# A change to a kernel

A Trainium2 kernel in raw Bass. Each change is traced through the code before it is run; then its result is given, and at the end why.

## The inputs

From the reference program:

~~~python
D_MODEL = 1024
BATCH = 1
SEQ = 512
DEPTH = 1
DEC_BATCH = 8
DEC_SEQ = 8
PAST_LEN = 4096
PAGE_SIZE = 128
HEAD_DIM = 64
N_HEADS_DIFF = 4
DIFF_V_DIM = 2 * HEAD_DIM
N_HEADS_DIL = 8
DIL_PAIRS = ((128, 1), (512, 4), (2048, 16))
WINDOW_MAX = 2048
Q_BLOCK = 128
D_FF = -(-8 * D_MODEL // (3 * 256)) * 256
ROPE_THETA = 10000.0
NORM_EPS = 1e-6
SUBLN_EPS = 1e-5
Q_A_COLS = N_HEADS_DIFF * 2 * HEAD_DIM
V_A_COLS = N_HEADS_DIFF * DIFF_V_DIM
QKV_B_COLS = N_HEADS_DIL * HEAD_DIM
QKV_COLS = 2 * Q_A_COLS + V_A_COLS + 3 * QKV_B_COLS
MIX_WIDTH = V_A_COLS + QKV_B_COLS
SPLIT_POINTS = (Q_A_COLS, 2 * Q_A_COLS, 2 * Q_A_COLS + V_A_COLS,
                2 * Q_A_COLS + V_A_COLS + QKV_B_COLS, 2 * Q_A_COLS + V_A_COLS + 2 * QKV_B_COLS)
SCALE = HEAD_DIM ** -0.5
kernel_name = "hymba_diff_dilated_decode_step"
_drawn_inputs = setup_inputs
def setup_inputs(seed: int = 0) -> dict:
    key = jax.random.key(seed)
    ks = jax.random.split(key, 24)
    f32 = jnp.float32
    n_pages = PAST_LEN // PAGE_SIZE
    n_pool = (5 * DEC_BATCH * n_pages + 3) // 4
    w_buf = min(WINDOW_MAX, PAST_LEN)
    def nrm(k, shape, scale=1.0):
        return scale * jax.random.normal(k, shape, f32)
    page_table = jax.random.permutation(ks[4], n_pool)[:DEC_BATCH * n_pages].reshape(DEC_BATCH, n_pages).astype(jnp.int32)
    return {
        "x_prompt": nrm(ks[0], (BATCH, SEQ, D_MODEL)),
        "x_sample": nrm(ks[1], (DEC_BATCH, DEC_SEQ, D_MODEL)),
        "cache_k_diff": nrm(ks[2], (DEPTH, n_pool, PAGE_SIZE, N_HEADS_DIFF, 2 * HEAD_DIM)),
        "cache_v_diff": nrm(ks[3], (DEPTH, n_pool, PAGE_SIZE, N_HEADS_DIFF, DIFF_V_DIM)),
        "page_table": page_table,
        "state_k_win": nrm(ks[5], (DEPTH, DEC_BATCH, w_buf, N_HEADS_DIL, HEAD_DIM)),
        "state_v_win": nrm(ks[6], (DEPTH, DEC_BATCH, w_buf, N_HEADS_DIL, HEAD_DIM)),
        "norm_attn_g": 1.0 + nrm(ks[7], (DEPTH, D_MODEL), 0.01),
        "w_in": nrm(ks[8], (DEPTH, D_MODEL, QKV_COLS), D_MODEL ** -0.5),
        "lambda_q1": nrm(ks[9], (DEPTH, HEAD_DIM), 0.1),
        "lambda_k1": nrm(ks[10], (DEPTH, HEAD_DIM), 0.1),
        "lambda_q2": nrm(ks[11], (DEPTH, HEAD_DIM), 0.1),
        "lambda_k2": nrm(ks[12], (DEPTH, HEAD_DIM), 0.1),
        "subln_g": 1.0 + nrm(ks[13], (DEPTH, DIFF_V_DIM), 0.01),
        "w_out": nrm(ks[14], (DEPTH, MIX_WIDTH, D_MODEL), MIX_WIDTH ** -0.5),
        "norm_ffn_g": 1.0 + nrm(ks[15], (DEPTH, D_MODEL), 0.01),
        "w_gate": nrm(ks[16], (DEPTH, D_MODEL, D_FF), D_MODEL ** -0.5),
        "w_up": nrm(ks[17], (DEPTH, D_MODEL, D_FF), D_MODEL ** -0.5),
        "w_down": nrm(ks[18], (DEPTH, D_FF, D_MODEL), D_FF ** -0.5),
        "norm_final_g": 1.0 + nrm(ks[19], (D_MODEL,), 0.01),
    }
def setup_inputs(seed=0):
    import zlib
    import numpy as np
    out = dict(_drawn_inputs(seed))
    spreads = {}
    factors = {'norm_attn_g': 5.638,
     'lambda_q1': 6.487,
     'lambda_k1': 8.0,
     'subln_g': 38.311,
     'norm_ffn_g': 32.178,
     'norm_final_g': 31.997,
     'lambda_q2': 8.0,
     'lambda_k2': 8.0}
    for name, (base, spread) in spreads.items():
        noise = np.random.default_rng([zlib.crc32(name.encode()), seed]).standard_normal(out[name].shape)
        drawn = base * np.exp(spread * noise) if base else spread * noise
        out[name] = __import__('jax').numpy.asarray(drawn.astype(out[name].dtype))
    for name, factor in factors.items():
        out[name] = (out[name] * factor).astype(out[name].dtype)
    return out
~~~

## The kernel

This version passes the check below. Parts that the changes do not touch are left out, as marked.

~~~python
import math
import numpy as np
import concourse.bass as bass
from concourse import mybir
F32 = mybir.dt.float32
F32R = mybir.dt.float32r
I32 = mybir.dt.int32
ALU = mybir.AluOpType
ACT = mybir.ActivationFunctionType
AX = mybir.AxisListType
ds = bass.ds
P = 128
D = 1024
KT = D // P
SEQ, DB, DT = 512, 8, 8
NS = DB * DT
NT = SEQ + NS
HALF = NT // 2
NBLK = 5
# ... lines 20 to 23 left out
FT = FF // P
# ... lines 25 to 28 left out
CW = 1408
# ... lines 30 to 80 left out
KSLOTS = sum(QUADS)
LAG = 8
SLOTS = KSLOTS + LAG + 1
# ... lines 84 to 97 left out
def has_v(t):
    return 0 <= t - LAG < KSLOTS
# ... lines 100 to 125 left out
    return n % 12 // 4
def tile_of(n):
    return 4 * (n // 12) + n % 4
def rope_no(n):
    return sum(kind_of(m) < 2 for m in range(n))
# ... lines 131 to 137 stand in the diff
    if t < 0:
        return PRE
    return min(PIECES, PRE + sum(SHARE[:t]) + -(-SHARE[t] * (i + 1) // 8))
def pieces(t, i):
    return range(upto(t, i - 1), upto(t, i))
# ... lines 143 to 151 left out
def x_order():
    out = []
    for t in range(SLOTS):
        for i in range(8):
            if i == 4 and has_v(t):
                out.append(("p", t))
            if i == 6 and has_v(t) and is_last(t - LAG):
                out.append(("m", t))
            if i == 6 and has_v(t - 1) and is_last(t - 1 - LAG):
                out.append(("o", item_of(t - 1 - LAG)[0]))
            for p in pieces(t, i):
                if p < OUT and p - ATTN in TURN_AT:
                    out.append(("h", TURN_AT.index(p - ATTN)))
    return {what: k for k, what in enumerate(out)}
def z_order():
    out = []
    for t in range(SLOTS):
# ... lines 169 to 199 left out
X_NO, Y_NO, Z_NO = x_order(), y_order(), z_order()
EXP_NO = {what: k for k, what in enumerate(w for t in range(SLOTS) for i in range(8) for w in exps_at(t, i))}
# ... lines 202 to 220 left out
PAIRS = FT // 2
BLOCK_OF = ((1, 0), (2, 3))
def product_no(n, j):
    if isinstance(n, int) and (n == 0 and j >= 2 or n == 1 and j < 2):
        return j + 3
    return n * 7 + (j + 1)
def form_no(order, n, form):
    if isinstance(n, int) and (n, form) in ((0, "S4"), (1, "A")):
        return 7 - n
    return n * 6 + (order.index(form) + 1)
HIGHS = ("A", "S2", "S3", "S1", "A22", "S4")
# ... lines 232 to 244 stand in the diff
    from contextlib import ExitStack
    ctx = ExitStack()
    with ctx:
        cursor = [(nc.sbuf_base + 63) // 64 * 64]
        def region(nbytes):
# ... lines 250 to 280 left out
        c_raw = at("c_raw", [P, 2, CW], W0)
        c_hi = [at("c_hi0", [P, CW], W0 + 16384, F32R), at("c_hi1", [P, CW], W0 + 27648, F32R)]
# ... lines 283 to 330 left out
        SB = region(4 * SCOLS)
# ... lines 332 to 348 left out
        t2, t1, t4, b22, t3 = (split_at(name, f0 + 9216 * n) for n, name in enumerate(("t2", "t1", "t4", "b22", "t3")))
# ... lines 350 to 367 left out
        p1 = at("p1", [P, 2, HALF], SB + 17664)
        assert SB + 17664 + 8 * HALF <= Q1 + 4096
        c_lo = [at("c_lo0", [P, CW], W0 + 22016, F32R), at("c_lo1", [P, CW], SB + 5376, F32R)]
# ... lines 371 to 415 left out
        S = ps[:, 2, :]
# ... lines 417 to 426 left out
        w_hi_done, w_lo_done, w_used, m_half = sem("w_hi_done"), sem("w_lo_done"), sem("w_used"), sem("m_half")
# ... lines 428 to 431 left out
        xn_done, xn_t, hhi_done, hlo_done = sem("xn_done"), sem("xn_t"), sem("hhi_done"), sem("hlo_done")
# ... lines 433 to 435 left out
        x_full, x_free, y_full, y_free = sem("x_full"), sem("x_free"), sem("y_full"), sem("y_free")
# ... lines 437 to 465 left out
        e_copied, e_t, e_added = sem("e_copied"), sem("e_t"), sem("e_added")
# ... lines 467 to 470 left out
        b1_high, b1_low = sem("b1_high"), sem("b1_low")
        t_sum, t_high, t_low = sem("t_sum"), sem("t_high"), sem("t_low")
        prod_done = sem("prod_done")
        p1_kept, u2_kept, p7_kept, u4_kept = sem("p1_kept"), sem("u2_kept"), sem("p7_kept"), sem("u4_kept")
# ... lines 475 to 481 left out
        w_up = ins["w_up"].rearrange("l (k p) c -> p (l k) c", p=P)
# ... lines 483 to 487 left out
        C_OUT, C_DOWN, C_ALL = 24, 32, 32 + 16
# ... lines 489 to 513 left out
        def _(sp):
# ... lines 515 to 550 left out
            def load_pair(n, par, i, w, at_first=False):
                if not at_first:
                    sp.wait_ge(form_low, form_no(LOWS, n - 2, "A22"))
                sp.dma_start(g_raw[:, par, :, :], w[:, :, ds(i * (2 * P), 2 * P)]).then_inc(raw_in[par], 16)
            def c_chunk(n, j, cols, src):
                sp.wait_ge(w_lo_done, n - 1)
                if n < C_DOWN + 2:
                    sp.wait_ge(form_low, form_no(LOWS, 2 * PAIRS - 2 + j, "A22"))
                sp.dma_start(c_raw[:, j, 0:cols * P].rearrange("p (k c) -> p k c", c=P), src).then_inc(w_landed[j], 16)
# ... lines 560 to 667 left out
            for t in range(SLOTS):
                for i in range(8):
# ... lines 670 to 675 left out
                    if i == 0 and has_v(t - 1) and t < KSLOTS:
                        load_values(t, 1)
                    if i == 6 and has_v(t) and t + 1 < KSLOTS:
# ... lines 679 to 683 left out
                        load_values(KSLOTS, 1)
                    if (t, i) == (KSLOTS - 1, 6):
                        load_values(KSLOTS + 1, 0)
                    if (t, i) == (KSLOTS, 0):
                        load_values(KSLOTS + 2, 1)
# ... lines 689 to 698 stand in the diff
                for par, w in enumerate((w_gate, w_up)):
                    load_pair(i * 2 + par, par, i, w)
                    for q in (2 * par, 2 * par + 1):
                        shift_window(name, b, q)
            with sp.Fori(1, DB + 1) as i:
                load_both(i, "v_win", i - 1)
            with sp.Fori(DB + 1, PAIRS) as i:
                load_both(i, "k_win", i - 4)
            def down_chunk(m, c):
                c_chunk(m * 2 + (C_DOWN + c), c, DOWN_K, w_down[:, c * DOWN_K:(c + 1) * DOWN_K, m * P:(m + 1) * P])
            for m in range(KT):
# ... lines 710 to 714 left out
                if m == 1:
                    sp.wait_ge(prod_done, product_no(2 * PAIRS - 1, 6))
# ... lines 717 to 731 left out
        def _(pool):
            def split(n):
                pool.wait_ge(w_hi_done, n + 1)
                nc.gpsimd.tensor_tensor(w_lo[:, n % 3, :], w_raw[:, n % 3, :],
                                        w_hi[:, n % 2, :].bitcast(F32), ALU.subtract).then_inc(w_lo_done, 1)
# ... lines 737 to 742 left out
            def out_split(n):
# ... lines 744 to 749 left out
                pool.wait_ge(w_hi_done, n + 1)
                cols = slice(m % 4 * P, m % 4 * P + P)
                nc.gpsimd.tensor_tensor(o_lo[:, n % 2, :].rearrange("p (k c) -> p k c", c=P), wo_sb[:, m // 4, :, cols],
                                        o_hi[n % 2][:, :].bitcast(F32).rearrange("p (k c) -> p k c", c=P), ALU.subtract)\
                    .then_inc(w_lo_done, 1)
            def main(p):
# ... lines 756 to 758 left out
                if p < OUT and p - ATTN in HEAD_SCALE_AT:
                    head_scale(HEAD_SCALE_AT.index(p - ATTN))
# ... lines 761 to 765 left out
            def c_split(n, j, width):
                pool.wait_ge(w_hi_done, n + 1)
                nc.gpsimd.tensor_tensor(c_lo[j][:, 0:width], c_raw[:, j, 0:width],
                                        c_hi[j][:, 0:width].bitcast(F32), ALU.subtract).then_inc(w_lo_done, 1)
# ... lines 770 to 772 left out
            split(0)
            for p in range(PRE):
                main(p)
            for t in range(SLOTS):
                for i in range(8):
# ... lines 778 to 784 stand in the diff
        def _(pe):
            def norm_transposes(u, blk):
                r = ROWS[blk]
                pe.wait_ge(xn_done, u + 1)
                if u < NBLK and blk >= 3:
                    pe.wait_ge(hlo_done, 2 * (u - 2))
                if u >= NBLK and 2 <= blk < 4:
                    pe.wait_ge(hhi_done, 2 * (u - 1))
                for kt in range(KT):
                    src = xn if u < NBLK else xn2
                    last = nc.tensor.transpose(norm_bank(u, blk, kt // 4)[:, (kt % 4) * P:(kt % 4) * P + r],
                                               src[0:r, u % 2, kt * P:(kt + 1) * P], ident[0:r, 0:r])
                last.then_inc(xn_t, 1)
            def project(n, j):
                c, kk = divmod(j, 4)
                if j == 0:
                    pe.wait_ge(w_lo_done, n + 1)
# ... lines 802 to 805 left out
                for k in (2 * kk, 2 * kk + 1):
                    w = slice(k * P, k * P + P)
                    for wt, act, at_first in ((w_hi[:, n % 2, w], h_hi, True), (w_hi[:, n % 2, w], h_lo, False),
                                              (w_lo[:, n % 3, w], h_hi, False)):
                        last = nc.tensor.matmul(M[c][:, 0:HALF], wt, act[:, k, c * HALF:(c + 1) * HALF],
                                                start=k == 0 and at_first, stop=k == KT - 1 and act is h_hi and not at_first)
# ... lines 812 to 864 left out
            def weigh(u):
# ... lines 866 to 871 left out
                cols = slice(qb * P, (qb + 1) * P)
                for c in range(2 if T >= 4 else 1):
                    for kb in range(qb + 1):
# ... lines 875 to 879 left out
                        else:
                            last = nc.tensor.matmul(Y[:, cols], weights_t, v_tok[:, kb, T * P:(T + 1) * P],
                                                    start=kb == 0, stop=kb == qb)
                last.then_inc(pv_done, 1)
            def turn_head(g):
# ... lines 885 to 888 left out
                pe.wait_ge(x_free, X_NO["h", g])
                for blk in range(4):
                    last = nc.tensor.transpose(X[:, blk * P:(blk + 1) * P], oT[:, g, blk * P:(blk + 1) * P], ident[:, :])
                last.then_inc(x_full, 1)
            def main(p):
# ... lines 894 to 904 left out
                elif p >= NORM:
# ... lines 906 to 910 left out
                    if step == 0 and 0 <= blk < 4:
                        norm_transposes(NBLK + blk, blk)
# ... lines 913 to 918 left out
                else:
# ... lines 920 to 929 left out
                    if e in TURN_AT:
                        turn_head(TURN_AT.index(e))
            def out_tile(m, kk):
                if kk == 0:
                    pe.wait_ge(w_lo_done, m + 25)
# ... lines 935 to 938 left out
                for k in (2 * kk, 2 * kk + 1):
                    w = slice(k * P, k * P + P)
                    if m == 0:
                        pe.wait_ge(x_free, X_NO["h", k] + 1)
                    for wt, act, at_first in ((o_hi[m % 2][:, w], mix_h, True), (o_hi[m % 2][:, w], mix_l, False),
                                              (o_lo[:, m % 2, w], mix_h, False)):
                        last = nc.tensor.matmul(M[m % 2], wt, act[:, k, :], start=k == 0 and at_first,
                                                stop=k == KT - 1 and act is mix_h and not at_first)
                if kk == 3:
                    last.then_inc(w_used, 1)
            def turn_back_prompt(m):
                pe.wait_ge(e_copied, m + 1)
                if m:
                    pe.wait_ge(e_added, m)
# ... lines 953 to 984 left out
            def turn_probs(t):
# ... lines 986 to 988 left out
                if X_NO["p", t]:
                    pe.wait_ge(x_free, X_NO["p", t])
# ... lines 991 to 993 left out
                last.then_inc(x_full, 1)
            def turn_new_probs(t):
                it = item_of(t - LAG)[0]
                pe.wait_ge(exp_done, EXP_NO[it, 8] + 1)
                pe.wait_ge(x_free, X_NO["m", t])
                nc.tensor.transpose(X[0:NS, 0:P], s_sb[:, mini0(it):mini0(it) + NS], ident[:, :]).then_inc(x_full, 1)
            def weigh_values(t, h):
# ... lines 1001 to 1003 left out
                pe.wait_ge(x_free, X_NO["p", t] + 1)
# ... lines 1005 to 1017 left out
            def weigh_new_values(t):
                it = item_of(t - LAG)[0]
                s = it // 4
                pe.wait_ge(x_free, X_NO["m", t] + 1)
# ... lines 1022 to 1033 left out
            FORMS = ((a_h[:, 0:4, :], a_l[:, 0:4, :], "A", b1_h[:, 0:4, :], b1_l[:, 0:4, :], None),
                     (a_h[:, 4:8, :], a_l[:, 4:8, :], "A", b1_h[:, 4:8, :], b1_l[:, 4:8, :], None),
                     (s2_h, s2_l, "S2", t2[0], t2[1], "T2"), (s3_h, s3_l, "S3", t3[0], t3[1], "T3"), (s1_h, s1_l, "S1", t1[0], t1[1], "T1"),
                     (a22_h, a22_l, "A22", t4[0], t4[1], "T4"), (s4_h, s4_l, "S4", b22[0], b22[1], "B22"))
            def multiply(n, par, j):
                w_h, w_l, form, act_h, act_l, act_form = FORMS[j]
# ... lines 1040 to 1046 stand in the diff
                    pe.wait_ge(p1_kept, n + 1)
                elif j == 4:
                    pe.wait_ge(u2_kept, n + 1)
                elif j == 5:
                    pe.wait_ge(p7_kept, n + 1)
                elif j == 6:
                    pe.wait_ge(u4_kept, n + 1)
                for k in range(4):
                    for wt, act, at_first in ((w_h, act_h, True), (w_h, act_l, False), (w_l, act_h, False)):
                        last = nc.tensor.matmul(ps[:, bank, 0:HALF], wt[:, k, :], act[:, k, :],
                                                start=j in (0, 1, 3) and k == 0 and at_first, stop=k == 3 and wt is w_l,
                                                skip_group_check=True)
                last.then_inc(prod_done, 1)
            def turn_output(it):
                pe.wait_ge(o_scaled, it + 1)
                pe.wait_ge(x_free, X_NO["o", it])
                nc.tensor.transpose(X[:, 0:P], o_row[:, :], ident[:, :]).then_inc(x_full, 1)
            pe.wait_ge(norm_in[0], 32)
            for blk in range(NBLK):
                norm_transposes(blk, blk)
# ... lines 1067 to 1070 left out
            for t in range(SLOTS):
                for i in range(8):
                    if i == 4 and has_v(t):
# ... lines 1074 to 1076 left out
                    if i == 6 and has_v(t) and is_last(t - LAG):
                        turn_new_probs(t)
                    if i == 6 and has_v(t - 1) and is_last(t - 1 - LAG):
# ... lines 1080 to 1084 left out
                    if i == 5 and has_v(t):
                        weigh_values(t, 0)
                    if i == 7 and has_v(t):
# ... lines 1088 to 1093 left out
                        pe.wait_ge(z_free[1], Z_NO["s", 4])
                        nc.tensor.matmul(Z[1][:, 0:4 * NS], ones[:, :], sub_sq_s[:, :, :].rearrange("p g t -> p (g t)"),
                                         start=True, stop=True).then_inc(z_full[1], 1)
                    if (t, i) == (KSLOTS + 5, 4):
                        pe.wait_ge(norm_s_done, 1)
# ... lines 1099 to 1108 stand in the diff
                    w = slice(k * P, k * P + P)
                    pair, odd = divmod(k0 + k, 2)
                    if split_now:
                        pe.wait_ge(alo_done, pair + 1)
                    for wt, low, at_first in ((c_hi, False, True), (c_hi, True, False), (c_lo, False, False)):
                        for c in range(2):
                            block = BLOCK_OF[odd][c]
                            last = nc.tensor.matmul(
# ... lines 1117 to 1119 left out
                                stop=stop and k == kts - 1 and wt is c_lo)
# ... lines 1121 to 1127 left out
                last.then_inc(m_done, 1)
            def turn_back(e, j, first=False):
                pe.wait_ge(e_copied, e + 1)
                if not first:
                    pe.wait_ge(e_added, e)
# ... lines 1133 to 1144 stand in the diff
            for j in range(2, 7):
                multiply(1, 1, j)
            def multiply_all(i):
                for par in range(2):
                    n = i * 2 + par
                    pe.wait_ge(a0_done if par else silu0_done, i)
                    multiply(n, par, 0)
                    pe.wait_ge(c11_done, n - 1)
                    multiply(n, par, 1)
                    multiply(n, par, 2)
                    pe.wait_ge(c21_done, n - 1)
                    for j in range(3, 7):
                        multiply(n, par, j)
            with pe.Fori(1, PAIRS) as i:
                multiply_all(i)
            def down_tile(m, j, first=False):
                if first:
                    pe.wait_ge(silu0_done, PAIRS)
                    pe.wait_ge(c11_done, 2 * PAIRS - 1)
                    if j:
                        pe.wait_ge(c21_done, 2 * PAIRS - 1)
                        pe.wait_ge(a0_done, PAIRS)
                else:
                    pe.wait_ge(e_copied, m + (KT - 1))
                product(m * 2 + C_DOWN, 0, DOWN_K, j, stop=False, split_now=first and j == 0)
                product(m * 2 + (C_DOWN + 1), 1, DOWN_K, j, start=False, k0=DOWN_K, split_now=first and j == 0)
# ... lines 1171 to 1173 left out
            with pe.Fori(0, 2) as i:
# ... lines 1175 to 1181 left out
            product(C_ALL - 2, 0, DOWN_K, 1, stop=False)
            turn_back(2 * KT - 2, 0)
            product(C_ALL - 1, 1, DOWN_K, 1, start=False, k0=DOWN_K)
            turn_back(2 * KT - 1, 1)
        @block.scalar
        def _(act):
# ... lines 1188 to 1196 left out
            def norm_hi(u, blk, h):
                r = ROWS[blk]
                act.wait_ge(xn_t, u + 1)
                for q in range(2):
                    nc.scalar.activation(h[:, 4 * q:4 * q + 4, blk * P:blk * P + r],
                                         norm_bank(u, blk, q).rearrange("p (k c) -> p k c", k=4)[:, :, 0:r], ACT.Copy)\
                        .then_inc(hhi_done, 1)
            def split_hi(n):
# ... lines 1205 to 1207 left out
                nc.scalar.activation(w_hi[:, n % 2, :], w_raw[:, n % 3, :], ACT.Copy).then_inc(w_hi_done, 1)
# ... lines 1209 to 1261 left out
            def main(p):
# ... lines 1263 to 1280 left out
                elif p >= NORM:
                    r = p - NORM
                    if r == 0:
                        act.wait_ge(e_added, KT)
                        act.wait_ge(scored, KSLOTS)
                    if r % 2 == 0 and r < 8:
                        blk = r // 2
                        act.wait_ge(sumsq_done, NBLK + blk)
                        norm_stats(NBLK + blk, blk)
                    if r % 2 == 0 and 2 <= r < 10:
                        norm_root(NBLK + (r - 2) // 2, (r - 2) // 2)
                    if r % 2 == 1 and 5 <= r < 13:
                        norm_hi(NBLK + (r - 5) // 2, (r - 5) // 2, h2)
                    if r == 12:
                        for kh in range(2):
                            k = slice(4 * kh, 4 * kh + 4)
                            nc.scalar.activation(b1_h[:, k, :], h2[:, k, 0:HALF], ACT.Copy).then_inc(b1_high, 1)
                elif p >= OUT:
                    m, kk = divmod(p - OUT, 4)
                    if p == OUT:
                        mix(KT - 1)
                    if m < KT - 1 and kk == 0:
# ... lines 1303 to 1305 left out
                else:
# ... lines 1307 to 1318 left out
                    if e in SQUARES_AT:
                        head_squares(SQUARES_AT.index(e))
                    if e in ROOT_AT:
                        w = ROOT_AT.index(e)
# ... lines 1323 to 1325 left out
                    if e - 1 in TURN_AT:
                        mix(TURN_AT.index(e - 1))
# ... lines 1328 to 1337 left out
            def mix(g):
                act.wait_ge(scores_done, 4 * g + 4)
                act.wait_ge(x_full, X_NO["h", g] + 1)
                nc.scalar.activation(mix_h[:, g, :], X, ACT.Copy, scale=g_sub8 if g < 4 else 1.0).then_inc(mix_hi, 1)
            def out_split_hi(n):
# ... lines 1343 to 1348 left out
                nc.scalar.activation(o_hi[n % 2][:, :].rearrange("p (k c) -> p k c", c=P),
                                     wo_sb[:, m // 4, :, m % 4 * P:m % 4 * P + P], ACT.Copy).then_inc(w_hi_done, 1)
# ... lines 1351 to 1373 left out
            def evac_probs(t):
                q = t - LAG
                act.wait_ge(x_full, X_NO["p", t] + 1)
# ... lines 1377 to 1379 left out
                nc.scalar.activation(pt_sb[r].rearrange("p m (k t) -> p k m t", k=4),
                                     X[r].rearrange("p (k m t) -> p k m t", k=4, t=DT), ACT.Copy).then_inc(x_free, 1)
                if t > KSLOTS and has_v(t + 2):
                    for k in range(pages_of(q + 2)):
                        place_values(act, q + 2, 4 + k, state_rows(sv, q + 2, 4 + k))
            def evac_new_probs(t):
                it = item_of(t - LAG)[0]
                act.wait_ge(x_full, X_NO["m", t] + 1)
                if it:
                    act.wait_ge(pv_items, it)
                nc.scalar.activation(ptm[:, :], X[0:NS, 0:P], ACT.Copy).then_inc(x_free, 1)
# ... lines 1391 to 1407 left out
            def high_a(n, par):
                act.wait_ge(raw_in[par], raw_count(n, par))
                nc.scalar.activation(a_h[:, :, :], g_raw[:, par, :, 0:P], ACT.Copy).then_inc(form_high, 1)
# ... lines 1411 to 1423 left out
                act.wait_ge(form_sum, sum_no(n, "S4"))
                nc.scalar.activation(s4_h[:, :, :], s2_t[:, :, :], ACT.Copy).then_inc(form_high, 1)
            PROMPT, SAMPLES = slice(0, SEQ - HALF), slice(SEQ - HALF, HALF)
            def high_t(t, form, cols):
                act.wait_ge(t_sum, t_sum_no(form, cols is SAMPLES))
                nc.scalar.activation(t[0][:, :, cols], t[2][:, :, cols], ACT.Copy).then_inc(t_high, 1)
            def high_b22(cols):
                nc.scalar.activation(b22[0][:, :, cols], h2[:, 4:8, HALF + cols.start:HALF + cols.stop], ACT.Copy)\
                    .then_inc(t_high, 1)
            def keep(n, par, j, dst, done):
                act.wait_ge(prod_done, product_no(n, j))
                nc.scalar.activation(dst[:, par, :], ps[:, BANKS[par][2 if j == 3 else 0], 0:HALF], ACT.Copy).then_inc(done, 1)
            def c_split_hi(n, j, half, width):
                act.wait_ge(w_landed[j], half * 16 - 240)
                act.wait_ge(w_used, n - 1)
                act.wait_ge(w_lo_done, n - 1)
                nc.scalar.activation(c_hi[j][:, 0:width], c_raw[:, j, 0:width], ACT.Copy).then_inc(w_hi_done, 1)
# ... lines 1441 to 1455 left out
            for t in range(SLOTS):
                for i in range(8):
                    if i == 4 and has_v(t):
                        evac_probs(t)
                    if i == 6 and has_v(t) and is_last(t - LAG):
# ... lines 1461 to 1465 left out
                    if i == 7 and t + 1 in FIRST[1:]:
                        fetch_q(FIRST.index(t + 1))
                    for it, c in exps_at(t, i):
                        exps(it, c)
                    if (t, i) == (KSLOTS + 1, 3):
                        act.wait_ge(o_written, 4)
                        nc.scalar.activation(sub_sq_s[:, :, :], oT_s[:, 0:4, :], ACT.Square).then_inc(sq_s_done, 1)
# ... lines 1473 to 1484 stand in the diff
                        high_t(t3, "T3", PROMPT)
                    if (t, i) == (KSLOTS + 7, 7):
# ... lines 1487 to 1495 stand in the diff
                        high_t(t4, "T4", PROMPT)
            act.wait_ge(xs_added, 1)
# ... lines 1498 to 1503 stand in the diff
            high_t(t1, "T1", SAMPLES)
            high_t(t4, "T4", SAMPLES)
            high_b22(SAMPLES)
            keep(1, 1, 0, p1, p1_kept)
            def sigmoid0(pair, first):
                act.wait_ge(prod_done, product_no(pair * 2, 6))
# ... lines 1510 to 1515 left out
            def turn(pair, par, first=False):
                n = pair * 2 + par
                if not first:
                    keep(n, par, 0, p1, p1_kept)
# ... lines 1520 to 1522 left out
                if par or not first:
                    act.wait_ge(prod_done, product_no(n, 1))
                    high_a(n + 1, 1 - par)
                keep(n, par, 2, u2, u2_kept)
                high_s2(n + 1)
                keep(n, par, 3, p7, p7_kept)
                keep(n, par, 4, u4, u4_kept)
                high_s3(n + 1)
                high_s1(n + 1)
                act.wait_ge(prod_done, product_no(n, 5))
# ... lines 1533 to 1535 left out
            def high_act(q, j):
                act.wait_ge(prod_done, product_no(2 * PAIRS - 1, j))
# ... lines 1538 to 1541 left out
            with act.Fori(1, PAIRS - 1) as i:
                turn(i, 0)
                turn(i, 1)
            turn(PAIRS - 1, 0)
            n = 2 * PAIRS - 1
            keep(n, 1, 0, p1, p1_kept)
            high_s4(n)
            sigmoids(PAIRS - 1)
            high_act(0, 1)
            keep(n, 1, 2, u2, u2_kept)
            c_split_hi(C_DOWN, 0, C_DOWN // 2, DOWN_K * P)
            keep(n, 1, 3, p7, p7_kept)
            high_act(1, 1)
            keep(n, 1, 4, u4, u4_kept)
            high_act(2, 1)
            high_act(3, 1)
            act.wait_ge(prod_done, product_no(n, 6))
            c_split_hi(C_DOWN + 1, 1, C_DOWN // 2, DOWN_K * P)
            for q in range(4, PAIRS):
# ... lines 1561 to 1567 left out
            def down_turn(m, j, last=False):
                if not last:
                    for c in range(2):
                        c_split_hi(m * 2 + (C_DOWN + 2 + c), c, m + (C_DOWN // 2 + 1), DOWN_K * P)
                copy_e(m + KT, j, m * 2 + (C_DOWN + 2))
            down_turn(0, 0)
            down_turn(1, 1)
            with act.Fori(1, 3) as i:
# ... lines 1576 to 1578 left out
            def squares(cols, sums):
                for blk in range(NBLK):
                    r = ROWS[blk]
                    if blk:
                        act.wait_ge(sumsq_done, 2 * NBLK + blk + (0 if sums is ss else NBLK))
                    elif sums is rest:
                        act.wait_ge(sumsq_done, 3 * NBLK)
                    at0 = 2 * NBLK if sums is ss else 0
                    nc.scalar.activation(y_junk[0:r, cols], x[0:r, blk, cols], ACT.Square,
# ... lines 1588 to 1590 left out
            act.wait_ge(e_added, 2 * KT - 1)
            squares(slice(0, D - P), ss)
            down_turn(7, 1, last=True)
            act.wait_ge(e_added, 2 * KT)
# ... lines 1595 to 1602 left out
        def _(dve):
# ... lines 1604 to 1628 left out
            def norm_lo(u, blk, hi, lo):
                r = ROWS[blk]
                for q in range(2):
                    dve.wait_ge(hhi_done, 2 * u + q + 1)
                    s = (slice(None), slice(4 * q, 4 * q + 4), slice(blk * P, blk * P + r))
                    V.tensor_tensor(lo[s], norm_bank(u, blk, q).rearrange("p (k c) -> p k c", k=4)[:, :, 0:r],
                                    hi[s].bitcast(F32), ALU.subtract).then_inc(hlo_done, 1)
# ... lines 1636 to 1674 left out
            def normalise(u):
# ... lines 1676 to 1680 left out
                if u < 16:
# ... lines 1682 to 1685 left out
                    V.scalar_tensor_tensor(out=prob[:, u % 4, 0, 0:n], in0=prob[:, u % 4, 0, 0:n], scalar=r[:, k:k + 1],
                                           in1=prob[:, u % 4, 1, 0:n], op0=ALU.mult, op1=ALU.subtract).then_inc(weights, 1)
# ... lines 1688 to 1696 left out
            def main(p):
# ... lines 1698 to 1701 left out
                elif p >= NORM:
# ... lines 1703 to 1709 left out
                    if r == 12:
                        for kh in range(2):
                            dve.wait_ge(b1_high, kh + 1)
                            k = slice(4 * kh, 4 * kh + 4)
                            V.tensor_tensor(b1_l[:, k, :], h2[:, k, 0:HALF], b1_h[:, k, :].bitcast(F32), ALU.subtract)\
# ... lines 1715 to 1721 left out
                elif p >= ATTN:
# ... lines 1723 to 1728 left out
                    if e in MEAN_AT:
                        head_mean(MEAN_AT.index(e))
                    if e in INVERT_AT:
                        for g in range(*NORMED[INVERT_AT.index(e)]):
# ... lines 1733 to 1736 left out
                    if e - 2 in TURN_AT:
                        mix(TURN_AT.index(e - 2))
            def mix(g):
                dve.wait_ge(mix_hi, g + 1)
                hi = mix_h[:, g, :].bitcast(F32)
                if g < 4:
                    V.scalar_tensor_tensor(out=mix_l[:, g, :], in0=X, scalar=g_sub8, in1=hi, op0=ALU.mult, op1=ALU.subtract)\
                        .then_inc(x_free, 1)
                else:
                    V.tensor_tensor(mix_l[:, g, :], X, hi, ALU.subtract).then_inc(x_free, 1)
            def add_out(m):
# ... lines 1748 to 1751 left out
                V.tensor_tensor(x[:, 0:4, m * P:(m + 1) * P], x[:, 0:4, m * P:(m + 1) * P],
                                Y.rearrange("p (b c) -> p b c", b=4), ALU.add).then_inc(e_added, 1)
# ... lines 1754 to 1769 left out
            def keep_new_scores(t):
# ... lines 1771 to 1773 left out
                if t >= LAG:
                    dve.wait_ge(x_full, X_NO["p", t] + 1)
# ... lines 1776 to 1779 left out
            def keep_scores(t):
# ... lines 1781 to 1783 left out
                if t >= LAG:
                    dve.wait_ge(x_full, X_NO["p", t] + 1)
# ... lines 1786 to 1845 left out
            def write_output(it):
                dve.wait_ge(x_full, X_NO["o", it] + 1)
                V.tensor_copy(o_row[:, :], X[:, 0:P]).then_inc(x_free, 1)
                dve.wait_ge(x_free, X_NO["o", it] + 1)
                col = o_row[:, :].rearrange("p (f s c t) -> p f s c t", f=4, s=2, c=2)
                pair = it % 4
                cols = slice(2 * DT * pair, 2 * DT * pair + 2 * DT)
                if it >= 4:
                    for c in range(2):
                        r = slice(64 * c, 64 * c + 64)
                        last = V.tensor_copy(oT_s[r, 4:8, cols].rearrange("p f (s t) -> p f s t", s=2), col[r, :, :, c, :])
                    last.then_inc(o_written, 1)
                else:
                    V.tensor_tensor(oT_s[:, 0:4, cols].rearrange("p f (s t) -> p f s t", s=2), col[:, :, :, 0, :],
                                    col[:, :, :, 1, :], ALU.add).then_inc(o_written, 1)
            def sum_s1_s2(n, par, at_first=False):
# ... lines 1862 to 1866 left out
                V.tensor_tensor(s2_t[:, :, :], s1_t[:, :, :], lhs(par, 0, 0), ALU.subtract).then_inc(form_sum, 1)
            def sum_s3(n, par):
                V.tensor_tensor(s3_t[:, :, :], lhs(par, 0, 0), lhs(par, 1, 0), ALU.subtract).then_inc(form_sum, 1)
            def sum_s4(n, par):
                dve.wait_ge(form_low, form_no(LOWS, n, "S2"))
                V.tensor_tensor(s2_t[:, :, :], lhs(par, 0, 1), s2_t[:, :, :], ALU.subtract).then_inc(form_sum, 1)
            def low(n, form, dst, src, high):
                dve.wait_ge(form_high, form_no(HIGHS, n, form))
                V.tensor_tensor(dst[:, :, :], src, high[:, :, :].bitcast(F32), ALU.subtract).then_inc(form_low, 1)
            def low_a(n, par):
                low(n, "A", a_l, g_raw[:, par, :, 0:P], a_h)
# ... lines 1878 to 1887 left out
            PROMPT, SAMPLES = slice(0, SEQ - HALF), slice(SEQ - HALF, HALF)
            def b(kh, c, cols):
                return h2[:, 4 * kh:4 * kh + 4, c * HALF + cols.start:c * HALF + cols.stop]
            def t_at(t, cols):
                return t[2][:, :, cols]
            def sum_t3(cols):
                V.tensor_tensor(t_at(t3, cols), b(1, 1, cols), b(0, 1, cols), ALU.subtract).then_inc(t_sum, 1)
            def sum_t2(cols):
                dve.wait_ge(t_sum, t_sum_no("T3", cols is SAMPLES))
                V.tensor_tensor(t_at(t2, cols), t_at(t3, cols), b(0, 0, cols), ALU.add).then_inc(t_sum, 1)
            def sum_t1(cols):
                V.tensor_tensor(t_at(t1, cols), b(0, 1, cols), b(0, 0, cols), ALU.subtract).then_inc(t_sum, 1)
            def sum_t4(cols):
# ... lines 1901 to 1910 stand in the diff
            norm_blocks()
            dve.wait_ge(const_in, 16 * N_CONST)
            V.tensor_tensor(lam_prod[:, :, :], lam_in[:, 0:4:2, :], lam_in[:, 1:4:2, :], ALU.mult).then_inc(lam_step, 1)
            dve.wait_ge(lam_step, 1)
            V.tensor_reduce(lam_sum, lam_prod[:, :, :], AX.X, ALU.add).then_inc(lam_step, 1)
            V.tensor_scalar(g_sub8, g_sub, 1.0 - LAMBDA_INIT, None, ALU.mult).then_inc(lam_step, 1)
            dve.wait_ge(lam_e, 1)
            V.tensor_scalar(lam, lam_exp[:, 0:1], lam_exp[:, 1:2], LAMBDA_INIT, ALU.subtract, ALU.add).then_inc(lam_step, 1)
# ... lines 1919 to 1925 left out
            dve.wait_ge(sign_step, 1)
            dve.wait_ge(zero_set, 1)
            for i in range(4):
                turn_page(0, i)
            for t in range(SLOTS):
# ... lines 1931 to 1946 stand in the diff
                        dve.wait_ge(pv_half[1], KSLOTS - 2)
                        sum_t3(PROMPT)
                    if (t, i) == (KSLOTS + 7, 3):
                        dve.wait_ge(pv_half[1], KSLOTS - 1)
                        sum_t2(PROMPT)
                    if (t, i) == (KSLOTS + 7, 4):
                        low_t(t3, "T3", PROMPT)
                    if i == 1 and has_v(t - 1) and is_last(t - 1 - LAG):
                        scale_output(item_of(t - 1 - LAG)[0])
                    if (t, i) == (KSLOTS + 8, 7):
                        sum_t4(PROMPT)
# ... lines 1958 to 1964 stand in the diff
                        turn_page(t + 1, i - 4)
                    for p in pieces(t, i):
                        main(p)
                    if (t, i) == (0, 2):
                        fetch_first_q()
                    if i == 5 and has_v(t) and is_last(t - LAG):
                        sum_weights(item_of(t - LAG)[0])
                    if i == 6 and has_v(t - 1) and is_last(t - 1 - LAG):
# ... lines 1973 to 1990 left out
            def residual(e, m):
                dve.wait_ge(e_t, e + 1)
                V.tensor_tensor(x[:, 0:4, ds(m * P, P)], x[:, 0:4, ds(m * P, P)],
                                tr_ps[:, 0, :].rearrange("p (b c) -> p b c", b=4), ALU.add)
# ... lines 1995 to 2005 stand in the diff
            sum_t4(SAMPLES)
            low_t(t2, "T2", SAMPLES)
# ... lines 2008 to 2014 stand in the diff
            def c11(pair, par):
                n = pair * 2 + par
                dve.wait_ge(prod_done, product_no(n, 1))
                dve.wait_ge(p1_kept, n + 1)
                V.tensor_tensor(block_at(pair, par, slice(1, 2)).squeeze(1), ps[:, BANKS[par][1], 0:HALF], p1[:, par, :], ALU.add)\
# ... lines 2020 to 2025 left out
            def c21(pair, par):
                n = pair * 2 + par
                dve.wait_ge(prod_done, product_no(n, 5))
# ... lines 2029 to 2035 left out
            def gated(pair):
                dve.wait_ge(prod_done, product_no(pair * 2 + 1, 6))
# ... lines 2038 to 2044 left out
            def turn(pair, par, first=False):
# ... lines 2046 to 2054 left out
                if par or not first:
                    low_a(n + 1, other)
                low_s2(n + 1)
                sum_s4(n + 1, other)
                dve.wait_ge(prod_done, product_no(n, 3))
                sum_s3(n + 1, other)
                c22(pair, par)
                dve.wait_ge(prod_done, product_no(n, 4))
# ... lines 2063 to 2066 left out
            def low_act(q):
                dve.wait_ge(ahi_done, q + 1)
                V.tensor_tensor(a_lo[:, q, :, :], a[:, q, :, :], a_hi[q][:, :, :].bitcast(F32), ALU.subtract).then_inc(alo_done, 1)
            turn(0, 0, True)
            turn(0, 1, True)
            with dve.Fori(1, PAIRS - 1) as i:
                turn(i, 0)
                turn(i, 1)
            turn(PAIRS - 1, 0)
# ... lines 2076 to 2088 stand in the diff
            def times_gain(cols):
                n = cols.stop - cols.start
                V.tensor_tensor(xg[:, 0:4, cols], x[:, 0:4, cols], g_final[:, cols].unsqueeze(1).to_broadcast([P, 4, n]), ALU.mult)
                V.tensor_tensor(xg4[0:NS, cols], x[0:NS, 4, cols], g_final[0:NS, cols], ALU.mult).then_inc(xg_done, 1)
            dve.wait_ge(norm_in[2], 16)
            dve.wait_ge(e_added, 2 * KT - 1)
# ... lines 2095 to 2098 left out
            dve.wait_ge(e_added, 2 * KT)
# ... lines 2100 to 2111 left out
_INS = ["x_prompt", "x_sample", "cache_k_diff", "cache_v_diff", "page_table", "state_k_win", "state_v_win",
        "norm_attn_g", "w_in", "lambda_q1", "lambda_k1", "lambda_q2", "lambda_k2", "subln_g", "w_out",
        "norm_ffn_g", "w_gate", "w_up", "w_down", "norm_final_g"]
# ... lines 2115 to 2119 left out
def kernel(**inputs):
# ... lines 2121 to 2127 left out
    for name, a in arrays.items():
        ins[name[3:]] = nc.dram_tensor(name, a.shape, mybir.dt.from_np(a.dtype), kind="ExternalInput").ap()
# ... lines 2130 to 2134 left out
~~~

## The check

Each version is built for the chip and then run in the instruction-level simulator with its race detector on. The run must end, and the outputs must be finite and agree with the reference within bounds. A version can fail by a data race, a semaphore race, a deadlock, NaN or inf, wrong values, a read of memory that it has not written, or a refusal by the build. The simulator fills memory that was never written with NaN and refuses most reads of bytes that still belong to an earlier tile.

## Change 1, to the kernel above

~~~diff
--- before.py
+++ after.py
@@ -131,7 +131,7 @@
 def tok_no(n):
     return sum(kind_of(m) > 0 for m in range(n))
 GROUP_AT = {(9, 2): 0, (13, 2): 1, (21, 2): 2}
-SHARE = [6] * 8 + [8] * 14 + [5] * 20 + [4, 3] + [2] * 6 + [1] + [0] * (SLOTS - 51)
+SHARE = [6] * 8 + [8] * 14 + [5] * 20 + [4, 4] + [3] * 4 + [0] * (SLOTS - 48)
 def upto(t, i):
     if i < 0:
         t, i = t - 1, 7
@@ -232,13 +232,14 @@
 LOWS = ("A", "S2", "S1", "S3", "A22", "S4")
 SUMS = ("S1", "S2", "S4", "S3")
 T_SUMS = ("T3", "T2", "T4", "T1")
-T_SPLITS = ("T3", "T2", "B22", "T1", "T4", "T2", "T3", "T1", "T4", "B22")
+T_HIGHS = (("T3", 0), ("T2", 0), ("B22", 0), ("T1", 0), ("T4", 0), ("T2", 1), ("T3", 1), ("T1", 1), ("T4", 1), ("B22", 1))
+T_LOWS = (("T3", 0), ("T2", 0), ("T1", 0), ("T2", 1), ("T3", 1), ("T1", 1), ("T4", 0), ("T4", 1), ("B22", 0), ("B22", 1))
 def sum_no(n, form):
     return n * 4 + (SUMS.index(form) + 1)
 def t_sum_no(form, samples):
     return 4 * samples + T_SUMS.index(form) + 1
-def t_split_no(form, samples):
-    return (T_SPLITS.index(form, 5) if samples else T_SPLITS.index(form)) + 1
+def t_no(order, form, samples):
+    return order.index((form, samples)) + 1
 def half_end(t, h):
     return PAGE_NO[t, 4 * h + pages_of(t) - 1] + 1
 def build(nc, ins, outs):
@@ -689,10 +690,11 @@
                         load_values(KSLOTS + 1, 1)
                     if i == 6 and t >= KSLOTS and has_v(t + 3):
                         load_values(t + 3, 0)
+                        if not has_v(t + 4):
+                            load_pair(1, 1, 0, w_up, True)
                     if (t, i) == (KSLOTS + 1, 1):
                         sp.wait_ge(e_t, KT)
                         load_pair(0, 0, 0, w_gate, True)
-                        load_pair(1, 1, 0, w_up, True)
             sp.wait_ge(pv_items, ITEMS)
             load_x(4)
             def load_both(i, name, b):
@@ -778,7 +780,7 @@
                     for p in pieces(t, i):
                         main(p)
             pool.wait_ge(o_scaled, ITEMS)
-            with pool.Fori(C_DOWN // 2, C_ALL // 2) as i:
+            with pool.Fori(C_DOWN // 2 + 1, C_ALL // 2) as i:
                 for j in range(2):
                     c_split(i * 2 + j, j, DOWN_K * P)
         @block.tensor
@@ -1040,7 +1042,7 @@
                 bank = BANKS[par][(0, 1, 0, 2, 0, 2, 0)[j]]
                 pe.wait_ge(form_low, form_no(LOWS, n, form))
                 if act_form:
-                    pe.wait_ge(t_low, t_split_no(act_form, True))
+                    pe.wait_ge(t_low, t_no(T_LOWS, act_form, 1))
                 else:
                     pe.wait_ge(b1_low, 2)
                 if j == 2:
@@ -1099,10 +1101,6 @@
                         pe.wait_ge(z_free[1], len(Z_NO))
                         pe.wait_ge(wo_in, 16 * 8)
                         sample_out(0)
-                    if (t, i) == (SLOTS - 1, 6):
-                        pe.wait_ge(hhi_done, 2 * (NBLK + 4))
-                        multiply(0, 0, 0)
-                        multiply(0, 0, 1)
             def product(n, j, kts, bank, start=True, stop=True, k0=0, split_now=False):
                 pe.wait_ge(w_lo_done, n + 1)
                 for k in range(kts):
@@ -1133,12 +1131,15 @@
                 tok_transposes(y_feat[:, j, :], e_t)
             pe.wait_ge(o_written, ITEMS)
             sample_out(4).then_inc(xs_out, 1)
+            pe.wait_ge(hhi_done, 2 * (NBLK + 4))
+            multiply(0, 0, 0)
+            multiply(0, 0, 1)
+            pe.wait_ge(x_free, len(X_NO))
+            pe.wait_ge(e_added, KT)
+            norm_transposes(2 * NBLK - 1, NBLK - 1)
             pe.wait_ge(o_scaled, ITEMS)
             multiply(1, 1, 0)
             multiply(1, 1, 1)
-            pe.wait_ge(x_free, len(X_NO))
-            pe.wait_ge(e_added, KT)
-            norm_transposes(2 * NBLK - 1, NBLK - 1)
             for j in range(2, 7):
                 multiply(0, 0, j)
             pe.wait_ge(xs_added, 1)
@@ -1473,12 +1474,12 @@
                     if (t, i) == (KSLOTS + 2, 0):
                         act.wait_ge(z_free[1], Z_NO["s", 4] + 1)
                         nc.scalar.activation(sub_r_s[:, :], sub_r_s[:, :], ACT.Sqrt).then_inc(rms_s_done, 1)
-                    if (t, i) == (KSLOTS + 6, 0):
+                    if (t, i) == (KSLOTS + 4, 2):
                         act.wait_ge(norm_s_done, 1)
                         high_a(0, 0)
-                    if (t, i) == (KSLOTS + 6, 2):
+                    if (t, i) == (KSLOTS + 4, 5):
                         high_s2(0)
-                    if (t, i) == (KSLOTS + 6, 5):
+                    if (t, i) == (KSLOTS + 5, 5):
                         high_s3(0)
                         high_s1(0)
                     if (t, i) == (KSLOTS + 7, 3):
@@ -1487,9 +1488,6 @@
                         high_t(t2, "T2", PROMPT)
                         high_a22(0, 0)
                     if (t, i) == (KSLOTS + 8, 7):
-                        keep(0, 0, 0, p1, p1_kept)
-                        act.wait_ge(prod_done, product_no(0, 1))
-                        high_a(1, 1)
                         act.wait_ge(pv_items, ITEMS)
                         high_b22(PROMPT)
                         high_t(t1, "T1", PROMPT)
@@ -1498,6 +1496,9 @@
             act.wait_ge(sumsq_done, 2 * NBLK - 1)
             norm_stats(2 * NBLK - 1, NBLK - 1)
             norm_root(2 * NBLK - 1, NBLK - 1)
+            keep(0, 0, 0, p1, p1_kept)
+            act.wait_ge(prod_done, product_no(0, 1))
+            high_a(1, 1)
             norm_hi(2 * NBLK - 1, NBLK - 1, h2)
             high_t(t2, "T2", SAMPLES)
             high_t(t3, "T3", SAMPLES)
@@ -1901,10 +1902,10 @@
                 dve.wait_ge(t_sum, t_sum_no("T2", cols is SAMPLES))
                 V.tensor_tensor(t_at(t4, cols), b(1, 0, cols), t_at(t2, cols), ALU.subtract).then_inc(t_sum, 1)
             def low_t(t, form, cols):
-                dve.wait_ge(t_high, t_split_no(form, cols is SAMPLES))
+                dve.wait_ge(t_high, t_no(T_HIGHS, form, cols is SAMPLES))
                 V.tensor_tensor(t[1][:, :, cols], t_at(t, cols), t[0][:, :, cols].bitcast(F32), ALU.subtract).then_inc(t_low, 1)
             def low_b22(cols):
-                dve.wait_ge(t_high, t_split_no("B22", cols is SAMPLES))
+                dve.wait_ge(t_high, t_no(T_HIGHS, "B22", cols is SAMPLES))
                 V.tensor_tensor(b22[1][:, :, cols], b(1, 1, cols), b22[0][:, :, cols].bitcast(F32), ALU.subtract)\
                     .then_inc(t_low, 1)
             dve.wait_ge(norm_in[0], 32)
@@ -1931,16 +1932,17 @@
                 for i in range(8):
                     if i == 6 and has_k(t) and is_last(t):
                         keep_new_scores(t)
-                    if (t, i) == (KSLOTS + 5, 4):
-                        dve.wait_ge(x_full, X_NO["p", KSLOTS + 5] + 1)
+                    if (t, i) == (KSLOTS + 4, 1):
+                        dve.wait_ge(x_full, X_NO["p", KSLOTS + 1] + 1)
                         sum_s1_s2(0, 0, True)
-                    if (t, i) == (KSLOTS + 6, 1):
+                    if (t, i) == (KSLOTS + 4, 6):
                         low_a(0, 0)
-                    if (t, i) == (KSLOTS + 6, 4):
                         low_s2(0)
                         sum_s4(0, 0)
+                    if (t, i) == (KSLOTS + 5, 4):
+                        dve.wait_ge(x_full, X_NO["p", KSLOTS + 4] + 1)
                         sum_s3(0, 0)
-                    if (t, i) == (KSLOTS + 6, 6):
+                    if (t, i) == (KSLOTS + 5, 7):
                         low_s1(0)
                         low_s3(0)
                     if (t, i) == (KSLOTS + 7, 1):
@@ -1958,7 +1960,6 @@
                         sum_t1(PROMPT)
                         low_t(t2, "T2", PROMPT)
                         low_a22(0, 0)
-                        low_a(1, 1)
                     if i < 4:
                         turn_page(t, i + 4)
                     else:
@@ -1995,11 +1996,10 @@
                 V.tensor_tensor(x[0:NS, 4:5, ds(m * P, P)], x[0:NS, 4:5, ds(m * P, P)], tr_ps[0:NS, 1:2, 0:P], ALU.add)\
                     .then_inc(e_added, 1)
             add_sample_out()
-            low_b22(PROMPT)
+            low_t(t1, "T1", PROMPT)
             norm_mean(2 * NBLK - 1, NBLK - 1)
-            low_t(t1, "T1", PROMPT)
             norm_rows(2 * NBLK - 1, NBLK - 1)
-            low_t(t4, "T4", PROMPT)
+            low_a(1, 1)
             dve.wait_ge(hhi_done, 4 * NBLK)
             sum_t3(SAMPLES)
             sum_t2(SAMPLES)
@@ -2008,7 +2008,9 @@
             sum_t1(SAMPLES)
             low_t(t3, "T3", SAMPLES)
             low_t(t1, "T1", SAMPLES)
+            low_t(t4, "T4", PROMPT)
             low_t(t4, "T4", SAMPLES)
+            low_b22(PROMPT)
             low_b22(SAMPLES)
             def block_at(pair, par, blocks):
                 return g_act[:, blocks, :] if par == 0 else a[:, ds(pair, 1), blocks, :].squeeze(1)
@@ -2076,13 +2078,23 @@
             low_s4(2 * PAIRS - 1)
             c11(PAIRS - 1, 1)
             silu(PAIRS - 1)
+            def low_chunk(c):
+                dve.wait_ge(w_hi_done, C_DOWN + c + 1)
+                V.tensor_tensor(c_lo[c][:, :], c_raw[:, c, :], c_hi[c][:, :].bitcast(F32), ALU.subtract).then_inc(w_lo_done, 1)
             low_act(0)
+            low_chunk(0)
             low_act(1)
+            low_act(2)
             c22(PAIRS - 1, 1)
             c21(PAIRS - 1, 1)
-            low_act(2)
+            low_act(3)
+            low_act(4)
+            low_chunk(1)
+            low_act(5)
+            low_act(6)
+            low_act(7)
             gated(PAIRS - 1)
-            for q in range(3, PAIRS):
+            for q in range(8, PAIRS):
                 low_act(q)
             with dve.Fori(0, KT - 1) as m:
                 residual(m + KT, m)
~~~

### Trace

1. Hunks in order.
- `SHARE`: tail `[4, 3] + [2]*6 + [1]` becomes `[4, 4] + [3]*4`.
- `T_SPLITS` becomes `T_HIGHS` and `T_LOWS`; `t_no` indexes either.
- SP: `load_pair(1, 1, 0, w_up, True)` (`g_raw[1]`, `raw_in[1]`) moves to a later slot.
- Pool: `Fori` starts at 17, so chunks 32 and 33 leave Pool.
- PE: `multiply` waits on `t_low` through `T_LOWS`; `multiply(0,0,0..1)` moves behind `sample_out(4)`, and `norm_transposes(9,4)` goes ahead of `multiply(1,1,0..1)`.
- ACT: forms of product 0 come earlier; `keep(0,0,0,...)` and `high_a(1,1)` come later.
- DVE: first forms earlier with new `x_full` waits, `low_a(1,1)` later, low halves of T reordered, `low_chunk` added, `low_act` reordered.

2. `SHARE` total. Old: 48+112+100+7+12+1 = 280. New: 48+112+100+8+12 = 280. The prefix is 48 entries instead of 51, padded with `SLOTS - 48`. All pieces are still issued, and the first 43 entries agree, so "h" pieces before `OUT` should not move. `X_NO` and its siblings are recomputed from the same function in any case.

3. Where does NORM land? If NORM starts 13 pieces from the end (`r == 12` is the last printed test), its first piece moves from slot 44 to slot 43: `ceil(4*(i+1)/8)` reaches 4 at i=6. ACT then executes `act.wait_ge(scored, KSLOTS)` at (43,6). `KSLOTS` is not printed. If it is 44, slot 43 is the last key slot and ACT waits for scoring in the same slot. Does PE need a later ACT instruction to finish it? The printed ACT work of that slot that PE needs, `evac_probs` at i=4, stands earlier in the loop body. Page copies are DVE's `turn_page`. The scoring lines are left out, so no cycle is shown, but this is a tight point. Middle pieces: r=4..6 fall in slot 45 and r=10..12 in slot 47.

4. At r=12 ACT writes `b1_h` and DVE writes `b1_l`, now about three slots earlier. Does something live stand there? The layout lines are left out. No printed line shows an overlap.

5. T counting. ACT issues T3, T2 for PROMPT, then B22, T1, T4 for PROMPT, then T2, T3, T1, T4, B22 for SAMPLES: exactly `T_HIGHS`. DVE issues T3 P=1, T2 P=2, T1 P=3, T2 S=4, T3 S=5, T1 S=6, T4 P=7, T4 S=8, B22 P=9, B22 S=10: exactly `T_LOWS`. PE waits 4, 5, 6, 8, 10 for T2, T3, T1, T4, B22, and each count covers both column ranges. Sums keep T3, T2, T4, T1 in both halves. Delaying `low_t(t4, "T4", PROMPT)` leaves the intervening sums in SAMPLES columns only.

6. SP load. `i == 6`, `has_v(t + 3)` and not `has_v(t + 4)` gives t+3-8 = KSLOTS-1, so t = KSLOTS+4, once. It comes after the old place, and its reader `high_a(1,1)` waits `raw_in[1]`. SP's preceding `load_values` depends on value slots draining, not on product 1. No cycle.

7. Forms of product 0. DVE: S1 and S2 sums at (K+4,1). ACT: `high_a` (K+4,2), `high_s2` (K+4,5). DVE at (K+4,6): `low_a`, `low_s2`, `sum_s4`. DVE `sum_s3` (K+5,4), ACT `high_s3`, `high_s1` (K+5,5), DVE `low_s1`, `low_s3` (K+5,7). Sums run S1, S2, S4, S3; highs A, S2, S3, S1; lows A, S2, S1, S3. All three match their tuples. `sum_s4` overwrites `s2_t` after `low_s2`, which followed the high copy.

8. Are the earlier destinations free? The guards become `X_NO["p", KSLOTS + 1]` for S1/S2 and `X_NO["p", KSLOTS + 4]` for S3. PE posts those at i=4 of the named slots, before DVE's (K+4,1) and (K+5,4), so neither wait blocks on later work. Which bytes they protect is left out. ACT's `norm_s_done` wait at (K+4,2) needs DVE's increment before DVE's (K+4,6); that line is also left out, and PE waits for it at (K+5,4).

9. Product 0/1 transition. PE: (0,0)=1, (0,1)=2, transposes, (1,0)=3, (1,1)=4, (0,2)=5: this is `product_no`. `a_h` is overwritten by `high_a(1,1)` only after `prod_done` 2. `low_a(1,1)` waits `form_high` 6; highs are five for product 0, then this one. Lows give 6 likewise.

10. A cycle there? PE transposes u=9 wait `xn_done` 10 from `norm_rows`, which DVE issues before `low_a(1,1)`. ACT does stats and root before `keep`. PE's `multiply(0,0,*)` needs `hhi_done` 18, `b1_low` 2 and `form_low` 1, all from the slot loop. DVE's `add_sample_out` needs `sample_out(4)`, now ahead of the multiply. ACT's `norm_hi` needs the transposes, which do not need `high_a(1,1)`. The chain runs through.

11. PSUM there. Before, products (0,0), (0,1), (1,0), (1,1) all stood unread in part across `norm_transposes(9,4)`, since j=2 accumulates with `start` false onto the bank of the j=0 product, and DVE's `c11` reads the j=1 product only later. Their banks must therefore already be disjoint from the norm banks. `multiply(1,...)` keeps its `o_scaled` wait. Moving product 0 later keeps every earlier free wait before it.

12. `low_chunk`. Width: full 1408; the ACT high copy has `DOWN_K * P`. FT is 22 if FF is 2816, so DOWN_K = 11 and 11*128 = 1408, all written. Operands are SBUF and legal for VectorE. `low_chunk(0)` waits `w_hi_done` 33, `low_chunk(1)` 34.

13. Does `w_lo_done` keep its meaning with two engines? Pool's 32 increments precede: PE's last `out_tile` waited 32, and DVE's chunk comes after products that follow it. DVE gives 33 and 34. Pool's 35 waits `w_hi_done` 35, whose ACT copy waits `w_used` 33 from product 32. Its `split_now` loop reaches pair 5 and waits `alo_done` 6. DVE issues `low_chunk(1)` before `low_act(5)`, and the Trainium skill's queue statement in "PSUM — Partial Sum Buffer" calls VectorE's queue strict FIFO. So 34 precedes 35.

14. Deadlock at the tail? ACT: `high_act(0)`, chunk 32 high, `high_act(1)`, keep 4, `high_act(2..3)`, prod 6, chunk 33 high, rest. Chunk 33 high waits `w_lo_done` 32, not 33. PE's j=4, 5, 6 wait ACT keeps, and `form_low` and `t_low` counts that DVE issues ahead of `low_act(0)`. DVE `low_act(2)` before `c22` therefore waits on nothing behind it. `low_act(4..7)` before `gated` needs ACT's loop from 4; its body is left out, and no printed wait there needs `gated` for pairs below 10.

15. Do early `low_act` writes hit operands? `low_act(2)` follows keep 4 through `ahi_done`; `low_act(3)` follows `c21`; `low_act(4)` follows prod 6. The `a_lo` placement is left out; `c_lo` could already be written by Pool concurrently with `c21` and `gated`.

16. Weighing. All printed counts, orders and cycles close. The remaining exposure is hidden aliasing of the earlier first forms and `b1_h`, the `norm_s_done` position, and the `scored` wait one slot earlier. The riskiest new access is `low_chunk(1)` with its shared counter, closed by the `alo_done` wait at pair 5. The forecast is a pass.

Verdict before the run: it passes the check (chance of passing: 72 in 100).

### Result

The version failed with a data race.

~~~text
RaceCondition: Single-core race (core 0)
READ(h2_87) without proper synchronization with prior op WRITE(h2_87) which is Activation instruction #619, but this READ is only synchronized with Activation instructions through #616.
Prior Instruction I-13483 : ACT Activation wait:S[xn_t]>=8 out=[dt.float32@h2_87_set+256:[[4608, 128], [576, 4], [1, 128]]] in=[dt.float32@ps_set:[[4096, 128], [1, 512]], 0, 1, 0] func=ActivationFunctionType.Copy  update:S[hhi_done]++1
Current Instruction I-13495 : ACT Activation out=[dt.float32r@b1_h_85_set:[[2304, 128], [1, 1152]]] in=[dt.float32@h2_87_set:[[4608, 128], [576, 4], [1, 288]], 0, 1, 0] func=ActivationFunctionType.Copy  update:S[b1_high]++1
~~~

## Trying a fix

In the message, write #619 waits `xn_t` >= 8: it is `norm_hi(7, 2, h2)` with q = 0, h2 columns 256 to 383, and raises `hhi_done` to 15. The unsynchronised read is ACT's `b1_h` copy of columns 0 to 287. Queue order is not completion. Between them `norm_hi(8, 3, h2)` waits `xn_t` 9, but those transposes waited only `hhi_done` 14. With NORM likely 13 pieces before the end, the new `SHARE` tail moves r = 9 and r = 12 from slots 48 and 50 to 46 and 47, likely losing an incidental ordering. A repair must make ACT wait for its own writes. Waiting `hhi_done` 18, everything issued by r = 11, keeps the new schedule and also covers the later `high_b22(PROMPT)`. `high_b22(SAMPLES)` is covered through DVE's wait for 20 and `t_sum`.

~~~diff
--- before.py
+++ after.py
@@ -1294,4 +1294,5 @@
                         norm_hi(NBLK + (r - 5) // 2, (r - 5) // 2, h2)
                     if r == 12:
+                        act.wait_ge(hhi_done, 2 * (NBLK + 4))
                         for kh in range(2):
                             k = slice(4 * kh, 4 * kh + 4)
~~~

Count 18 is reached only when both copies of blocks 0 to 3 have completed, so each `b1_h` copy reads settled columns. ACT issued all those increments by r = 11, and their transposes need nothing behind r = 12, so no deadlock arises; no counter changes. The remaining risk is a second fault hidden behind this one, in the earlier first forms, another norm step that lost its slot distance, or the DVE chunks. A pass is likelier than not. Chance of passing: 70 in 100.

The patched version passed the check.

The run confirms that ACT's wait for `hhi_done` 18 cures this race, and the check found no second fault behind it; it was not run on a chip. The `b1_h` copies need only 16, so the wait also orders them behind block 3's two copies, which they do not read; `high_b22(PROMPT)` needs the rest. Waiting for 16 here and for 18 in `high_b22(PROMPT)` would order no more than each reader needs. The NORM offset and the lost incidental ordering are guesses at left-out lines.

## Why change 1 failed

The rule is that a same-engine read of written bytes needs a semaphore wait that carries the write's completion, directly or by a chain through other engines, or an explicit drain of that engine. The message shows it, and the Trainium skill's "VectorE: DVE Perf Modes" supports it. Before the change, waits met on the way to the later `r == 12` likely carried the order. That page measured staleness between consecutive instructions, and one intervening DVE op removed it. Here other ACT copies intervene, so chip harm is unclear.

The trace in hindsight. Step 4 failed. It quoted "At r=12 ACT writes `b1_h`" and asked only whether the destination was free. It never asked what ordered the source `h2`, although ACT's printed `r == 12` block waits on nothing.

Step 11 looked only at PE's waits when product 0 moved. Before the change ACT ran `keep(0, 0, 0, p1, p1_kept)` ahead of `high_b22(PROMPT)`, and its `prod_done` wait carried PE's wait for `hhi_done` 18. The move removed that chain; in the patched version ACT's wait at `r == 12` supplies that order. Step 16 weighed hidden aliasing, the `norm_s_done` position and the `scored` wait, and left out a source written by the reader's own engine. Its sentence "All printed counts, orders and cycles close" is false for the order of the `h2` writes before the `b1_h` copies. Step 13 named strict FIFO for the order of increments 34 and `alo_done` 6; the page's statement concerns the queue, and completion order was left unargued. The counts in steps 2, 5 and 9 hold on recount.

To carry over. When a schedule change moves a reader earlier, or moves an instruction whose wait orders others by a chain, find for each reader the wait, direct or by a chain, that covers its source writes, including writes by its own engine.
